# A change to a kernel

A Trainium2 kernel in raw Bass. Each change is traced through the code before it is run; then its result is given, and at the end why.

## The inputs

From the reference program:

~~~python
D_MODEL = 1024
BATCH = 1
SEQ = 256
DEPTH = 2
PLE_DIM = 256
GRID_W = 64
NA_HEADS = 8
NA_HEAD_DIM = 64
NA_ROWS = 8
NA_COLS = 16
NA_BAND = 2 * NA_COLS
NA_NCB = GRID_W // NA_COLS
NA_WIDTH = NA_HEADS * NA_HEAD_DIM
MLA_HEADS = 8
MLA_NOPE = 64
MLA_ROPE = 32
MLA_V = 64
MLA_Q_LORA = 768
MLA_KV_LORA = 256
MLA_WIDTH = MLA_HEADS * MLA_V
ROPE_THETA = 10000.0
Q_BLOCK = 128
N_IN = 3 * NA_WIDTH + MLA_Q_LORA + MLA_KV_LORA + MLA_ROPE + 2 * D_MODEL
D_FF = 2816
N_EXPERTS = 8
TOP_K = 2
D_FF_EXPERT = 3584
N_DENSE = (DEPTH + 1) // 2
N_MOE = DEPTH // 2
DEEPNORM_ALPHA = (2 * DEPTH) ** 0.25
DEEPNORM_BETA = (8 * DEPTH) ** -0.25
LN_EPS = 1e-5
RMS_EPS = 1e-6
MASK_VALUE = -1e30
DEPTH_2 = 1
HEAD_DIM = 64
N_HEADS_A = 4
N_HEADS_C = 4
N_HEADS_D = 4
CONV_CH = 4 * HEAD_DIM
CONV_K = 3
MIX_WIDTH = (N_HEADS_A + N_HEADS_C + N_HEADS_D) * HEAD_DIM + CONV_CH
N_GROUPS = MIX_WIDTH // HEAD_DIM
BLOCK = 128
CMP_LEN = 32
CMP_STRIDE = 16
CMP_HIDDEN = 256
SEL_BLOCK = 64
N_SELECT = 16
def setup_inputs(seed=0):
    out = dict(first_inputs(seed))
    for name, value in second_inputs(seed + 1).items():
        if name != "x":
            out[name + "_2"] = value
    return out
def setup_inputs(seed=0):
    import zlib
    import numpy as np
    out = dict(_drawn_inputs(seed))
    spreads = {}
    factors = {'b_gate': 8.0,
     'q_norm_g': 8.0,
     'w_uq': 2.714,
     'kv_norm_g': 8.0,
     'na_rpb': 8.0,
     'moe_b_router': 3.648,
     'b_gate_2': 8.0,
     'g_q_nsa_2': 8.0,
     'g_k_cmp_2': 8.0,
     'g_k_slc_2': 8.0,
     'g_k_win_2': 8.0,
     'pe_k_cmp_2': 7.783,
     'g_q_dil_2': 8.0,
     'g_k_dil_2': 8.0,
     'g_out_2': 3.729,
     'g_ffn_2': 4.663}
    for name, (base, spread) in spreads.items():
        noise = np.random.default_rng([zlib.crc32(name.encode()), seed]).standard_normal(out[name].shape)
        drawn = base * np.exp(spread * noise) if base else spread * noise
        out[name] = jnp.asarray(drawn.astype(out[name].dtype))
    for name, factor in factors.items():
        out[name] = (out[name] * factor).astype(out[name].dtype)
    return out
~~~

## The kernel

This version passes the check below. Parts that the changes do not touch are left out, as marked.

~~~python
from contextlib import ExitStack
import numpy as np
import concourse.bass as bass
from concourse import mybir
from concourse.alu_op_type import AluOpType as ALU
F32 = mybir.dt.float32
F32R = mybir.dt.float32r
I32 = mybir.dt.int32
U32 = mybir.dt.uint32
ACT = mybir.ActivationFunctionType
AX_X = mybir.AxisListType.X
P = 128
SEQ = 256
QT = SEQ // P
D = 1024
DT = D // P
LAYERS = 2
HD = 64
ALPHA = (2 * LAYERS) ** 0.25
# ... lines 20 to 26 left out
QLT, KVLT = Q_LORA // P, KV_LORA // P
# ... lines 28 to 32 left out
NOPE_TILES, ROPE_TILES = MLA_H * NOPE // P, MLA_H * ROPE // P
LAYER_D = QLT + KVLT + 4 + 1 + NOPE_TILES + 2
# ... lines 35 to 37 left out
FT = FF // P
EXPERTS, FFE = 8, 3584
# ... lines 40 to 58 left out
SLOPES_A, SLOPES_D = SLOPES[0::2], SLOPES[1::2]
SLOTS, SLOT = 7, 4096
# ... lines 61 to 67 left out
        for _ in range(2):
# ... lines 69 to 82 left out
MOE_ORDER = moe_order()
# ... lines 84 to 87 left out
SHORTS = 6
# ... lines 89 to 102 left out
    out, at = {}, 0
# ... lines 104 to 114 left out
def shape_constants():
# ... lines 116 to 157 left out
    put2("dist_cmp", np.where(dc >= 0, dc, far))
    put2("vis_cmp", dc >= 0)
# ... lines 160 to 166 stand in the diff
        def sb(name, shape, dt=F32):
            base_of[name] = -(-nc.sbuf_base // 32) * 32
            return ctx.enter_context(nc.sbuf_tensor(name, shape, dt))
        def parts(name, of, shape, first=0):
            return nc.alloc_sbuf_tensor_at(name, shape, F32R, offset=base_of[of] + 4 * first)
        def sem(name):
            return ctx.enter_context(nc.semaphore(name))
# ... lines 174 to 176 left out
        work = sb("work", [P, DT, SEQ])
# ... lines 178 to 183 left out
        std = sb("std", [P, 2, SEQ])
# ... lines 185 to 198 left out
        def tiles(ap, n):
            return ap.rearrange("p (t s) -> p t s", t=n)
        def const(name):
            return consts[:, slice(*CONST_AT[name])]
        def param(name):
            return params[:, slice(*PARAM_AT[name])]
        ring_lo = [parts(f"weights_rest{i}", "weight_ring", [P, SLOT], SLOT * i) for i in range(SLOTS)]
        q_na, k_na, v_na, v_mla = [tiles(a, n) for a, n in zip(cut(arena_gate, [1024] * 4), (4, 4, QT, QT))]
# ... lines 207 to 212 stand in the diff
        q_nope, q_rope, k_nope, k_rope = cut(arena_mla, [NOPE_TILES * SEQ, ROPE_TILES * SEQ, NOPE_TILES * SEQ, SEQ])
        q_nope, q_rope, k_nope = tiles(q_nope, NOPE_TILES), tiles(q_rope, ROPE_TILES), tiles(k_nope, NOPE_TILES)
        o_na, o_mla = [tiles(a, 4) for a in cut(arena_o, [1024, 1024])]
# ... lines 216 to 224 left out
        ff_w = [parts(f"ffn_weights_short{b}", "arena_gate", [P, 2048], 2048 * (1 - b)) for b in range(2)]
# ... lines 226 to 279 left out
        act_ps = [ctx.enter_context(nc.psum_tensor(f"act_ps{i}", [P, 512], F32)) for i in range(2)]
        dve_ps = [ctx.enter_context(nc.psum_tensor(f"dve_ps{i}", [P, 512], F32)) for i in range(2)]
        job_ps = [ctx.enter_context(nc.psum_tensor(f"job_ps{i}", [P, 512], F32)) for i in range(4)]
        score_ps, turn_ps, out_ps = job_ps[0:2], job_ps[2], job_ps[3]
        acc_ps = job_ps
# ... lines 285 to 293 left out
        dve_tile_ready, dve_tile_done = sem("dve_tile_ready"), sem("dve_tile_done")
        down_used = sem("down_used")
# ... lines 296 to 299 left out
        merged_short, merged_split = sem("merged_short"), sem("merged_split")
        act_w_short, pool_w_short, dve_w_short = sem("act_w_short"), sem("pool_w_short"), sem("dve_w_short")
# ... lines 302 to 312 stand in the diff
        scores_ready, max_ready, exp_done = sem("scores_ready"), sem("max_ready"), sem("exp_done")
        probs_ready, probsT_ready, probsT_copied = sem("probs_ready"), sem("probsT_ready"), sem("probsT_copied")
# ... lines 315 to 323 left out
        last_y, last_scattered, turn_added = [sem(f"last_y{i}") for i in range(2)], sem("last_scattered"), sem("turn_added")
# ... lines 325 to 336 left out
        group_normed, mix_ready, x_mixed = sem("group_normed"), sem("mix_ready"), sem("x_mixed")
        x_mixed_squared = sem("x_mixed_squared")
        out_ready, out_stored = sem("out_ready"), sem("out_stored")
        def panel(w, c0, c1):
            return w[:, c0:c1].rearrange("(k p) n -> p k n", p=P)
        def halves(src):
            k, n = src.shape[1], src.shape[2]
            def dmas(slot):
                dst = slot[:, 0:k * n].rearrange("p (k n) -> p k n", k=k)
                h = k // 2
                return [(dst[:, 0:h, :], src[:, 0:h, :]), (dst[:, h:k, :], src[:, h:k, :])]
            return dmas
# ... lines 349 to 353 left out
        def two_panels(w, c0):
            return pair_block(w, w, c0 // 256, c0 // 256 + 1)
# ... lines 356 to 358 left out
        def ple_block(l):
            def dmas(slot):
                return [(tiles(slot[:, 0:2 * D], 2), panel(t["w_ple"][l], 0, D)),
                        (tiles(slot[:, 2 * D:2 * D + 2 * SEQ], 2),
                         t["p"][l].rearrange("(k p) s -> p k s", p=P))]
            return dmas
        def ffn_plan(w1, w3, w2, f_tiles):
            return [(pair_block(w1, w3, i, i), "AADD") if kind == "pair" else
                    (down_block(w2, i, f_tiles), "W" * (min(4, f_tiles - 4 * i) // 2)) for kind, i in ffn_order(f_tiles)]
# ... lines 368 to 380 left out
        def layer_plan(l):
            w = t["w_in"][l]
            out = [(halves(panel(w, COL_LAT + c0, COL_LAT + c1)), "D" * ((c1 - c0) // P)) for c0, c1 in lat_blocks(l)]
            out += [(two_panels(w, COL_Q), "AAAA"), (two_panels(w, COL_K), "DDDD"), (None, "AA"),
                    (halves(panel(w, COL_ROPE, COL_ROPE + P)), "D"), (two_panels(w, COL_V), "AA"),
                    (halves(panel(t["w_uq"][l], 0, 384)), "AAA"), (halves(panel(t["w_uq"][l], 384, 768)), "AAA"),
# ... lines 387 to 394 stand in the diff
            if not l:
                out += [(None, "AAAA")]
# ... lines 397 to 414 left out
        for i, what in enumerate(("DDAAA", "AA", "AA", "AAAA", "AA", "AA")):
# ... lines 416 to 419 left out
        ffn_first.append(loads_of(plan))
        plan += [(None, "A")] + ffn_plan(t["w_gate_2"], t["w_up_2"], t["w_down_2"], FFT2)
        blocks, n, tiles_before = [], Counts(), []
# ... lines 423 to 434 stand in the diff
            units = []
# ... lines 436 to 442 stand in the diff
            units = []
# ... lines 444 to 449 left out
        def layer_unit_split(l, i):
            if i in POOL_UNITS:
                return pool_w_split, len(POOL_UNITS) * l + POOL_UNITS.index(i) + 1
            return dve_w_split, len(DVE_UNITS) * l + DVE_UNITS.index(i) + 1
# ... lines 454 to 497 left out
        block = ctx.enter_context(nc.Block())
# ... lines 499 to 558 left out
        def _(pool):
# ... lines 560 to 570 left out
            for l in range(LAYERS):
# ... lines 572 to 575 left out
                for i in POOL_UNITS:
                    block, c, _ = units[i]
                    half = slice(c * 2048, (c + 1) * 2048)
                    if i >= 2:
                        pool.wait_ge(*weights_landed(block))
                        pool.wait_ge(*units[i - 2][2])
                        nc.gpsimd.tensor_copy(ff_w[i % 2][:, :], ring[:, block % SLOTS, half]).then_inc(pool_w_short, 1)
# ... lines 583 to 585 left out
                    nc.gpsimd.tensor_tensor(ring_lo[block % SLOTS][:, half], ring[:, block % SLOTS, half], ff_w[i % 2][:, :],
# ... lines 587 to 593 stand in the diff
                for i in range(QT):
                    pool.wait_ge(moe_unit_done, (base + EXPERTS - 1) * UNITS + ROWS_FETCHED[i] - SHORTS)
                    pool.wait_ge(y_stored, 16 * ((EXPERTS - 1) * (turn + 1) + 1))
                    pool.wait_ge(x_rows_turned, base + EXPERTS)
# ... lines 598 to 629 left out
            def step(ins):
                nonlocal steps
                steps += 1
                ins.then_inc(conv_step, 1)
                pool.wait_ge(conv_step, steps)
# ... lines 635 to 648 left out
        def _(pe):
# ... lines 650 to 662 left out
            def dve_bank():
                i = n.d
                n.d += 1
                if i >= 2:
                    pe.wait_ge(dve_tile_done, i - 1)
                return dve_ps[i % 2]
            def product(out, lhs, rhs, first=True, last=True, after=None):
                for k in range(len(lhs)):
                    if after:
                        pe.wait_ge(*after(k))
                    m = nc.tensor.matmul(out, lhs[k], rhs[k], start=first and k == 0, stop=last and k == len(lhs) - 1)
                return m
            def cols(w, c0, c1):
                return [w[:, k, c0:c1] for k in range(w.shape[1])]
            def feature_tiles(what, w, rhs, tile=P, after=None):
                for j in range(w.shape[2] // tile):
                    out = act_bank() if what == "A" else dve_bank()
                    m = product(out[0:tile, 0:SEQ], cols(w, j * tile, (j + 1) * tile), rhs, after=after if j == 0 else None)
                    m.then_inc(act_tile_ready if what == "A" else dve_tile_ready, 1)
            def k_tiles(a, k=DT):
# ... lines 683 to 703 stand in the diff
                            m.then_inc(rows_turned, 1)
            def normed_x(k):
                return lambda i: (x_ready, DT * (k - 1) + i + 1)
            def attention(first, pairs, fill):
                def scores(p):
                    two = jobs[2 * p:2 * p + 2]
                    if p >= 1:
                        pe.wait_ge(exp_done, 2 * p)
                    if two[0]["normed"]:
                        pe.wait_ge(*two[0]["normed"])
# ... lines 714 to 737 left out
                def values(p):
                    two = jobs[2 * p:2 * p + 2]
# ... lines 740 to 745 left out
                            m = nc.tensor.matmul(out_ps[j["at"], p % 2 * SEQ:(p % 2 + 1) * SEQ], j["v"][i], probsT[0:ks, b, i, :],
                                                 start=i == 0, stop=i == tiles_k - 1)
# ... lines 748 to 758 left out
            def split_product(out, w, at, x_parts, after=None):
                short, rest = w
                for k in range(DT):
                    if after:
                        pe.wait_ge(*after(k))
                    for i, (a, x_part) in enumerate(((short, 0), (short, 1), (rest, 0))):
# ... lines 765 to 778 stand in the diff
                    block, c, _ = layer_units(l)[i]
                    pe.wait_ge(*layer_unit_split(l, i))
                    short, rest = tiles(ff_w[i % 2][:, :], 4), tiles(ring_lo[block % SLOTS][:, c * 2048:(c + 1) * 2048], 4)
                    if c == 0:
                        banks = [act_bank(), act_bank()]
                    for r, bank in enumerate(banks):
                        for k in range(4):
                            if i < 6 and r == 0:
                                pe.wait_ge(*after(4 * c + k))
# ... lines 788 to 802 left out
                            m = nc.tensor.transpose(bank[:, k * P:(k + 1) * P], x[:, 4 * half + k, i * P:(i + 1) * P], const("ident"))
                        m.then_inc(act_tile_ready, 1)
            def swiglu(f_tiles, after, by_rows=False):
                units = ffn_units(f_tiles, n)
                for u, (kind, block, c, pair, _) in enumerate(units):
                    pe.wait_ge(ffn_w_split, n.unit + u + 1)
                    half = slice(c * 2048, (c + 1) * 2048)
                    short, rest = ff_w[u % 2][:, :], ring_lo[block % SLOTS][:, half]
                    if kind == "w2":
                        pe.wait_ge(ffn_h_ready, n.pair + pair + 1)
                        short, rest = tiles(short, 2), tiles(rest, 2)
# ... lines 814 to 904 left out
                            m = nc.tensor.transpose(job_ps[0][0:CAP, i * P:(i + 1) * P], pick_gate[:, i, :], const("ident"))
# ... lines 906 to 938 left out
            for l in range(LAYERS):
                xs = k_tiles(x)
                for i, (c0, c1) in enumerate(lat_blocks(l)):
                    feature_tiles("D", weights(DT, c1 - c0, landed=l + i > 0), xs,
                                  after=None if i else normed_x(2 * l) if l else first_pieces)
# ... lines 944 to 958 left out
                norm_sum(const("ones"), k_tiles(z, QLT))
# ... lines 960 to 976 left out
                    feature_tiles("A", weights(QLT, 384), k_tiles(lat, QLT))
# ... lines 978 to 985 left out
                nc.tensor.matmul(dve_bank()[:, 0:SEQ], const("turn"), k_unturned, start=True, stop=True)\
                    .then_inc(dve_tile_ready, 1)
                heads_w = []
                def heads_tiles(o, j0, j1):
                    for j in range(j0, j1):
                        product(dve_bank()[:, 0:SEQ], cols(heads_w[-1], j * P, (j + 1) * P), k_tiles(o, 4)).then_inc(dve_tile_ready, 1)
                def beside_pair(p):
                    if p < layer_pairs:
                        if p % 2 == 0:
                            heads_w.append(weights(DT, 512))
                        for j in (2 * p, 2 * p + 1):
                            product(act_bank()[:, 0:SEQ], cols(heads_w[-1], j % 4 * P, (j % 4 + 1) * P), xs).then_inc(act_tile_ready, 1)
# ... lines 998 to 1002 left out
                heads_tiles(o_na, 2, DT)
# ... lines 1004 to 1011 stand in the diff
                def embedding(j0, j1):
                    for j in range(j0, j1):
# ... lines 1014 to 1033 stand in the diff
                        pe.wait_ge(sel_ready, 1)
                        bank = dve_bank()
                        nc.tensor.matmul(bank[:, 0:8], const("before"), sel[:, 0, 0:EXPERTS], start=True, stop=True)
                        product(bank[:, 8:16], [const("ones"), const("before")], [sel[:, i, 0:EXPERTS] for i in range(QT)])
                        product(bank[:, 16:24], [const("ones")] * QT, [sel[:, i, 0:EXPERTS] for i in range(QT)])\
                            .then_inc(dve_tile_ready, 1)
                    ple_rows(l, lambda k: (ffn_x_split, DT * l + k + 1), places)
                    pe.wait_ge(overflow_ready, 1)
                    more = pe.value_load(overflow[0:1, 0:1], min_val=0, max_val=1)
                    experts(0)
# ... lines 1044 to 1050 stand in the diff
                c0 = sum(COL2[other][1] for other in IN2_ORDER[i][:IN2_ORDER[i].index(name)])
                return [w[:, k, c0:c0 + COL2[name][1]] for k in range(DT)]
            def two_tiles(bank, lhs, ready, after=None):
                for j in range(2):
                    m = product(bank[:, j * SEQ:(j + 1) * SEQ], [a[:, j * P:(j + 1) * P] for a in lhs], zs, after=None if j else after)
                m.then_inc(ready, 1)
# ... lines 1057 to 1061 left out
            def head_mean_of(squares, count, ready=None):
                bank = act_bank()
                if ready:
                    pe.wait_ge(*ready)
# ... lines 1066 to 1083 left out
            def stick_scores():
                pe.wait_ge(act_tile_done, conv_inputs - 3)
                for pair in range(2):
                    banks = [dve_bank(), dve_bank()]
# ... lines 1088 to 1201 left out
        def _(act):
            n = Counts()
            def ready():
                i = n.a
                n.a += 1
                act.wait_ge(act_tile_ready, i + 1)
                return act_ps[i % 2]
# ... lines 1209 to 1211 left out
            def square(out, src, done, width=None):
                nc.scalar.activation(out, src, ACT.Square).then_inc(done, 1)
            def logs_and_exps():
                nc.scalar.preload_act_table_set("natural_log_exp_and_others")
            def inverse_root_of_sum(two, scale, eps, done):
# ... lines 1217 to 1245 stand in the diff
                def exp(a):
                    j = jobs[a]
# ... lines 1248 to 1251 left out
                    for i in range(QT):
                        src = (score_ps[a % 2][:, i * SEQ:(i + 1) * SEQ] if j["kind"] == "mla"
# ... lines 1254 to 1349 left out
            d_tiles = 0
            for l in range(LAYERS):
# ... lines 1352 to 1368 left out
                def gate_tiles(p):
                    for s in (2 * p, 2 * p + 1):
                        read(gates[s // DT][:, s % DT, :], ACT.Identity, bias=param("b_gate")[:, l * 16 + s:l * 16 + s + 1])
                attention(layer_pairs * l, layer_pairs, gate_tiles)
# ... lines 1373 to 1378 stand in the diff
                    act.wait_ge(*weights_landed(block))
                    nc.scalar.activation(ff_w[i % 2][:, :], ring[:, block % SLOTS, c * 2048:(c + 1) * 2048], ACT.Copy)\
                        .then_inc(act_w_short, 1)
# ... lines 1382 to 1393 stand in the diff
                    for j in range(4):
# ... lines 1395 to 1400 left out
                    d_tiles = d_ln + FT
                else:
# ... lines 1403 to 1408 left out
                    nc.scalar.activation(z_rows, x_tok, ACT.Copy, scale=ALPHA).then_inc(rows_scaled, 1)
                    for j in range(4):
# ... lines 1411 to 1414 left out
                        if j == 3:
                            act.wait_ge(*layer_units(l)[6][2])
# ... lines 1417 to 1426 left out
                    with act.If(more > 0):
# ... lines 1428 to 1440 stand in the diff
            def rooted(a, done):
                act.wait_ge(act_tile_done, n.a)
                nc.scalar.activation(a, a, ACT.Exp, scale=-0.5).then_inc(done, 1)
# ... lines 1444 to 1448 left out
            act.wait_ge(dve_tile_ready, d_tiles + 1)
            square(flat(sq_q), dve_ps[d_tiles % 2][:, :], head_squares_ready)
            act.wait_ge(dve_tile_ready, d_tiles + 2)
# ... lines 1452 to 1461 left out
            def stick_logs(pair):
# ... lines 1463 to 1465 left out
                part = slice(4 * pair, 4 * pair + 4)
# ... lines 1467 to 1471 left out
            def stick_exp(pair):
                act.wait_ge(dve_tile_done, d_stick + 6 + 2 * pair)
                part = slice(4 * pair, 4 * pair + 4)
# ... lines 1475 to 1540 left out
        def _(dve):
            n = Counts()
            V = nc.vector
            def ready():
                i = n.d
                n.d += 1
                dve.wait_ge(dve_tile_ready, i + 1)
                return dve_ps[i % 2]
            def step(ins):
                n.step += 1
                ins.then_inc(dve_step, 1)
# ... lines 1552 to 1592 stand in the diff
                    V.tensor_copy(ff_x[0][:, j, :], x[:, j, :]).then_inc(ffn_x_short, 1)
                if j >= 1:
                    dve.wait_ge(ffn_x_short, DT * l + j)
                    V.tensor_tensor(ff_x[1][:, j - 1, :], x[:, j - 1, :], ff_x[0][:, j - 1, :], ALU.subtract)\
                        .then_inc(ffn_x_split, 1)
# ... lines 1598 to 1601 left out
            def attention(first, pairs, between=None, fill=None):
                def maxima(a):
# ... lines 1604 to 1609 left out
                    if j["kind"] == "far":
                        if a == LAYERS * layer_jobs:
                            dve.wait_ge(const2_loaded, 32)
                        step(V.scalar_tensor_tensor(probs[:, b, :, 0:ks], j["bias"], -j["slope"],
                                                    tiles(bank[:, :], QT)[:, :, 0:ks], ALU.mult, ALU.add))
                        src = probs[:, b, :, 0:ks]
                    else:
                        src = tiles(bank[:, :], QT)
# ... lines 1618 to 1671 left out
            def act_tiles(k):
                a_tiles[0] += k
                dve.wait_ge(act_tile_done, a_tiles[0])
# ... lines 1675 to 1685 left out
            def split_layer_w(l, i):
                units = layer_units(l)
                block, c, _ = units[i]
                dve.wait_ge(*weights_landed(block))
                dve.wait_ge(*units[i - 2][2])
                half = slice(c * 2048, (c + 1) * 2048)
                V.tensor_copy(ff_w[i % 2][:, :], ring[:, block % SLOTS, half]).then_inc(dve_w_short, 1)
                dve.wait_ge(dve_w_short, layer_unit_split(l, i)[1])
                V.tensor_tensor(ring_lo[block % SLOTS][:, half], ring[:, block % SLOTS, half], ff_w[i % 2][:, :], ALU.subtract)\
                    .then_inc(dve_w_split, 1)
# ... lines 1696 to 1830 left out
            for l in range(LAYERS):
# ... lines 1832 to 1885 left out
                def merged_first(j):
                    dve.wait_ge(dve_tile_done, merged_at + j + 1)
                    V.tensor_copy(merged_parts[0][:, j, :], merged[:, j, :]).then_inc(merged_short, 1)
                def merged_rest(j):
                    dve.wait_ge(merged_short, DT * l + j + 1)
                    V.tensor_tensor(merged_parts[1][:, j, :], merged[:, j, :], merged_parts[0][:, j, :], ALU.subtract)\
                        .then_inc(merged_split, 1)
                for j in range(DT):
                    step(V.tensor_tensor(tmp[:, j % 2, :], ready()[:, 0:SEQ], gates[1][:, j, :], ALU.mult))
                    V.tensor_tensor(merged[:, j, :], merged[:, j, :], tmp[:, j % 2, :], ALU.add).then_inc(dve_tile_done, 1)
# ... lines 1896 to 1898 left out
                        merged_rest(j - 2)
# ... lines 1900 to 1912 stand in the diff
                    step(V.reciprocal(route[:, 4:6], route[:, 4:6]))
                    step(V.tensor_tensor(route[:, 6:8], route[:, 4:6], route[:, 2:4], ALU.mult))
                    expert_of, by_k = route[:, 8:12].rearrange("p (t n) -> p n t", n=2), lambda a: tiles(a, 2)
# ... lines 1916 to 1921 left out
                def embedded_gated(b):
                    i, half = b % 2, slice(b // 2 * 512, (b // 2 + 1) * 512)
                    step(V.tensor_tensor(embedded[i][:, half], embedded[i][:, half], ple_gates[l][:, i, half], ALU.mult))
                    return V.tensor_tensor(z_rows[:, i, half], z_rows[:, i, half], embedded[i][:, half], ALU.add)
                if l == 0:
# ... lines 1927 to 1944 stand in the diff
                    dve.wait_ge(rows_scaled, 1)
                    for b in range(4):
                        act_tiles(1)
# ... lines 1948 to 1955 left out
                else:
# ... lines 1957 to 1959 left out
                    with dve.If(more > 0):
                        for turn in range(1, PASSES):
                            dve.wait_ge(y_summed, QT * turn)
                            for b in range(4):
                                dve.wait_ge(last_scattered, 4 * (turn - 1) + b + 1)
                                V.tensor_tensor(z[:, 2 * b:2 * b + 2, :], z[:, 2 * b:2 * b + 2, :], tiles(acc_ps[b][:, :], 2),
                                                ALU.add).then_inc(turn_added, 1)
                            dve.wait_ge(turn_added, 4 * turn)
                            V.tensor_scalar(last_place, last_place, -float(CAP), None, ALU.add).then_inc(place_moved, 1)
                            dve.wait_ge(place_moved, turn)
                            experts(turn)
# ... lines 1971 to 1980 stand in the diff
                at = slice((LAYERS - 1) * DT + j, (LAYERS - 1) * DT + j + 1)
                V.tensor_scalar(x[:, j, :], (dve_ps + job_ps[0:2])[j // 2][:, j % 2 * SEQ:(j % 2 + 1) * SEQ], param("ln2_g")[:, at],
                                param("ln2_b")[:, at], ALU.mult, ALU.add).then_inc(x_ready, 1)
            V.tensor_scalar(g_q8[:, 0:1], param("g_q_nsa"), HD ** -0.5, None, ALU.mult)
            step(V.tensor_scalar(g_q8[:, 1:2], param("g_q_dil"), HD ** -0.5, None, ALU.mult))
# ... lines 1986 to 1992 left out
            by_gain(qa, tiles(bank[:, :], 2), g_q8[:, 0:1], sq_q).then_inc(dve_tile_done, 1)
            bank = ready()
            dve.wait_ge(head_roots_ready, 2)
            by_gain(kk[:, 0, :], bank[:, 0:SEQ], param("g_k_direct"), sq_kk).then_inc(dve_tile_done, 1)
# ... lines 1997 to 1999 left out
            def windows():
                dve.wait_ge(cmp_swapped, 32)
                for of_v, win, pe_name in ((0, win_k, "pe_k"), (1, win_v, "pe_v")):
                    for half, r in enumerate((lower, upper)):
                        src = cmp_in[:, (half + of_v) % 2, :]
# ... lines 2005 to 2009 left out
            def stick_soft_of(pair):
                dve.wait_ge(stick_log, pair + 1)
                part = slice(4 * pair, 4 * pair + 4)
# ... lines 2013 to 2146 left out
~~~

## The check

Each version is built for the chip and then run in the instruction-level simulator with its race detector on. The run must end, and the outputs must be finite and agree with the reference within bounds. A version can fail by a data race, a semaphore race, a deadlock, NaN or inf, wrong values, a read of memory that it has not written, or a refusal by the build. The simulator fills memory that was never written with NaN and refuses most reads of bytes that still belong to an earlier tile.

## Change 1, to the kernel above

~~~diff
--- before.py
+++ after.py
@@ -160,7 +160,7 @@
     return c, c2
 class Counts:
     def __init__(self):
-        self.a = self.d = self.w = self.m = self.block = self.unit = self.pair = self.step = self.norm = 0
+        self.a = self.d = self.w = self.m = self.u = self.block = self.unit = self.pair = self.step = 0
 def build(nc, t):
     with ExitStack() as ctx:
         base_of = {}
@@ -207,6 +207,7 @@
         ple_gates = [tiles(arena_mla[:, 2048 * l:2048 * (l + 1)], QT) for l in range(LAYERS)]
         embedded = [a[:, :, :, :].rearrange("p b t s -> p (b t s)") for a in (probs, probsT)]
         z_rows = z[:, :, :].rearrange("p t s -> p (t s)").rearrange("p (t d) -> p t d", t=QT)
+        alpha_ident = std[:, 0, 0:P]
         row_stats, row_mean, row_log, row_root = cut(tmp[:, 1, 0:32], [24, 4, 2, 2])
         merged_parts = [parts("merged_short", "arena_mla", [P, DT, SEQ]), parts("merged_rest", "arena_mla", [P, DT, SEQ], 2048)]
         gates = [work, z]
@@ -302,11 +303,11 @@
         pool_w_split, dve_w_split = sem("pool_w_split"), sem("dve_w_split")
         ffn_h_short, ffn_h_ready = sem("ffn_h_short"), sem("ffn_h_ready")
         act_step, dve_step = sem("act_step"), sem("dve_step")
-        norm_root_ready, lat_root_ready = sem("norm_root_ready"), sem("lat_root_ready")
+        lat_root_ready = sem("lat_root_ready")
         rows_normed, rows_turned, row_spread, row_logs, row_roots = (
-            sem("rows_normed"), sem("rows_turned"), sem("row_spread"), sem("row_logs"), sem("row_roots"))
+            [sem(f"rows_normed{i}") for i in range(QT)], sem("rows_turned"), sem("row_spread"), sem("row_logs"), sem("row_roots"))
         acc_ready, ple_unit_used, rows_scaled = sem("acc_ready"), sem("ple_unit_used"), sem("rows_scaled")
-        centred, squares_ready, scaled, x_ready = sem("centred"), sem("squares_ready"), sem("scaled"), sem("x_ready")
+        merged_unit_used, alpha_ready, x_ready = sem("merged_unit_used"), sem("alpha_ready"), sem("x_ready")
         z_ready, latents_ready, rms_ready, x_squared = sem("z_ready"), sem("latents_ready"), sem("rms_ready"), sem("x_squared")
         head_squares_ready, head_roots_ready, group_squared, group_roots_ready = (
             sem("head_squares_ready"), sem("head_roots_ready"), sem("group_squared"), sem("group_roots_ready"))
@@ -387,8 +388,8 @@
                     (halves(panel(t["w_ukv"][l], 0, 1024)), "D" * NOPE_TILES + "DAA"), (None, "D")]
             out += [(halves(panel(w, COL_GATE + 512 * i, COL_GATE + 512 * (i + 1))), "AAAA") for i in range(4)]
             out += [(halves(panel(t["w_na_o"][l], 0, D)), "D" * DT), (halves(panel(t["w_mla_o"][l], 0, D)), "D" * DT)]
-            out += [(two_panels(t["w_out"][l], 512 * i), "DDDD") for i in range(2)]
-            out += [(None, "D"), (ple_block(l), "A" * 5)]
+            out += [(halves(panel(t["w_out"][l], 512 * i, 512 * (i + 1))), "UU") for i in range(2)]
+            out += [(ple_block(l), "AAAA")]
             if l:
                 out += [(None, "D" + "A" * 4)]
             out += [(halves(panel(t["w_ple_gate"][l], 512 * i, 512 * (i + 1))), "AA") for i in range(2)]
@@ -423,12 +424,12 @@
         for at, (dmas, what) in enumerate(plan):
             if dmas:
                 tiles_before.append((n.a, n.d))
-            n.a, n.d, n.w, n.m = [at + what.count(kind) for at, kind in zip((n.a, n.d, n.w, n.m), "ADWM")]
+            n.a, n.d, n.w, n.m, n.u = [at + what.count(kind) for at, kind in zip((n.a, n.d, n.w, n.m, n.u), "ADWMU")]
             if at == router_at:
                 x_tok_at = n.a
             if dmas:
                 blocks.append((dmas, {"A": (act_tile_ready, n.a), "D": (dve_tile_ready, n.d),
-                                      "W": (down_used, n.w), "M": (mix_ready, n.m)}[what[-1]]))
+                                      "W": (down_used, n.w), "M": (mix_ready, n.m), "U": (merged_unit_used, n.u)}[what[-1]]))
         total = n
         conv_inputs = tiles_before[first_in2 + len(IN2_ORDER)][0]
         def layer_units(l):
@@ -436,7 +437,7 @@
             for i in range(8):
                 block, c = ple_block_at[l] + (i // 2 - 2 if i < 4 else i // 2 - 1), i % 2
                 a, d = tiles_before[block]
-                units.append((block, c, (dve_tile_ready, d + 2 * (c + 1)) if i < 4 else
+                units.append((block, c, (merged_unit_used, 4 * l + i + 1) if i < 4 else
                               (act_tile_ready, a + 2) if c else (ple_unit_used, 2 * l + i // 2 - 1)))
             return units
         def in_units(l):
@@ -587,7 +588,7 @@
                                             ALU.subtract).then_inc(pool_w_split, 1)
                 if l < LAYERS - 1:
                     mask_bias(l + 1)
-                    pool.wait_ge(dve_tile_done, LAYER_D + 3 * DT)
+                    pool.wait_ge(merged_unit_used, 4)
                     nc.gpsimd.memset(clear_rows, 0.0).then_inc(rows_clear, 1)
             def experts(turn):
                 base = EXPERTS * turn
@@ -683,21 +684,13 @@
                 return [a[:, i, :] for i in range(k)]
             def token_tiles(a, i, k=DT):
                 return [a[:, j, i * P:(i + 1) * P] for j in range(k)]
-            def last_tiles(count):
-                base = n.d - count
-                return lambda k: (dve_tile_done, base + k + 1)
             def norm_sum(matrix, src, after=None):
                 product(act_bank()[:, 0:SEQ], [matrix] * len(src), src, after=after).then_inc(act_tile_ready, 1)
-            def layer_norm(l, after, fill=None):
-                product(dve_bank()[:, 0:SEQ], [const("ones")] * DT, k_tiles(z), after=after).then_inc(dve_tile_ready, 1)
-                if fill:
-                    fill()
-                norm_sum(const("ones"), k_tiles(work), lambda i: (squares_ready, 4 * l + i // 2 + 1))
-            def turn_rows(l, banks):
+            def turn_rows(norm, banks):
                 for i in range(QT):
                     for j in range(DT):
                         if j % 4 == 0:
-                            pe.wait_ge(rows_normed, 4 * l + 2 * i + j // 4 + 1)
+                            pe.wait_ge(rows_normed[i], 2 * norm + j // 4 + 1)
                         m = nc.tensor.transpose(banks[j // 2][:, j % 2 * SEQ + i * P:j % 2 * SEQ + (i + 1) * P],
                                                 z_rows[:, i, j * P:(j + 1) * P], const("ident"))
                         if i == QT - 1 and j % 2:
@@ -765,14 +758,27 @@
                         m = nc.tensor.matmul(out, a[:, k, at], x_parts[x_part][:, k, :], start=(k == i == 0),
                                              stop=(k == DT - 1 and i == 2))
                 return m
-            def merged_tiles(l, after):
-                for i in range(4):
-                    block, c, _ = layer_units(l)[i]
-                    pe.wait_ge(*layer_unit_split(l, i))
-                    w = tiles(ff_w[i % 2][:, :], DT), tiles(ring_lo[block % SLOTS][:, c * 2048:(c + 1) * 2048], DT)
-                    for j in range(2):
-                        split_product(dve_bank()[:, 0:SEQ], w, slice(j * P, (j + 1) * P), merged_parts,
-                                      after if i == j == 0 else None).then_inc(dve_tile_ready, 1)
+            def residual_rows(l):
+                pe.wait_ge(alpha_ready, l + 1)
+                for b in range(4):
+                    for j in range(4):
+                        nc.tensor.matmul(acc_ps[b][:, j * P:(j + 1) * P], x[:, b % 2 * 4 + j, b // 2 * P:(b // 2 + 1) * P],
+                                         alpha_ident, start=j == 0, stop=False, skip_group_check=True)
+            def merged_rows(l, after):
+                for u in range(4):
+                    block, c, _ = layer_units(l)[u]
+                    pe.wait_ge(*layer_unit_split(l, u))
+                    short, rest = tiles(ff_w[u % 2][:, :], 4), tiles(ring_lo[block % SLOTS][:, c * 2048:(c + 1) * 2048], 4)
+                    for i in range(QT):
+                        for k in range(4):
+                            if u < 2 and i == 0:
+                                pe.wait_ge(*after(4 * c + k))
+                            for p, (a, w) in enumerate(((0, short), (1, short), (0, rest))):
+                                m = nc.tensor.matmul(acc_ps[2 * i + u // 2][:, :], merged_parts[a][:, 4 * c + k, i * P:(i + 1) * P], w[:, k, :],
+                                                     start=False, stop=(c == 1 and k == 3 and p == 2), skip_group_check=True)
+                        if u == 3 and i == 0:
+                            m.then_inc(acc_ready, 1)
+                    m.then_inc(merged_unit_used, 1)
                 n.block += 2
             def ple_rows(l, after, beside=None):
                 for i in range(4, 8):
@@ -1004,8 +1010,8 @@
                 heads_w.append(weights(4, D))
                 pe.wait_ge(out_copied, layer_pairs * (l + 1))
                 heads_tiles(o_mla, 0, DT)
-                merged_tiles(l, lambda k: (merged_split, DT * l + k + 1))
-                after = last_tiles(DT)
+                residual_rows(l)
+                merged_rows(l, lambda k: (merged_split, DT * l + k + 1))
                 i = n.block
                 w_ple = weights(2, D)
                 p_l = tiles(ring[:, i % SLOTS, 2 * D:2 * D + 2 * SEQ], 2)
@@ -1014,20 +1020,22 @@
                         half = slice(j // 2 * 512, (j // 2 + 1) * 512)
                         product(act_bank()[:, :], token_tiles(p_l, j % 2, 2), [w_ple[:, k, half] for k in range(2)])\
                             .then_inc(act_tile_ready, 1)
-                layer_norm(l, after, lambda: embedding(0, 1))
-                embedding(1, 4)
+                embedding(0, 2)
+                pe.wait_ge(dve_tile_done, n.d)
+                turn_rows(2 * l, dve_ps + job_ps[0:2])
+                embedding(2, 4)
                 if l == 0:
                     ple_rows(l, lambda k: (ffn_x_split, k + 1))
                     turn_x(l)
                     swiglu(FT, None, by_rows=True)
                     pe.wait_ge(act_tile_done, n.a)
-                    turn_rows(l, act_ps + job_ps[0:2])
+                    turn_rows(2 * l + 1, act_ps + job_ps[0:2])
                 else:
+                    pe.wait_ge(x_ready, DT * (2 * l + 1))
                     bank = dve_bank()
                     for i in range(QT):
                         m = product(bank[:, 8 * i:8 * i + 8], token_tiles(x, i),
-                                    [param("router_w")[:, 8 * k:8 * k + 8] for k in range(DT)],
-                                    after=normed_x(2 * l + 1) if i == 0 else None)
+                                    [param("router_w")[:, 8 * k:8 * k + 8] for k in range(DT)])
                     m.then_inc(dve_tile_ready, 1)
                     turn_x(l)
                     def places():
@@ -1044,7 +1052,7 @@
                     with pe.If(more > 0):
                         for turn in range(1, PASSES):
                             experts(turn)
-                    turn_rows(l, dve_ps + job_ps[0:2])
+                    turn_rows(2 * l + 1, dve_ps + job_ps[0:2])
             norm_sum(const("ones"), k_tiles(work), lambda k: (x_squared, k + 1))
             zs = k_tiles(z)
             def in2_cols(w, i, name):
@@ -1217,29 +1225,19 @@
                 read(two[:, 0, :], ACT.Ln, bias=const(eps), scale=scale)
                 act.wait_ge(act_tile_done, n.a)
                 nc.scalar.activation(two[:, 1, :], two[:, 0, :], ACT.Exp, scale=-0.5).then_inc(done, 1)
-            def layer_norm(l, last_centred, beside, after_root):
-                logs_and_exps()
-                for b in range(4):
-                    if b < 3:
-                        act.wait_ge(centred, 3 * l + b + 1)
-                    else:
-                        act.wait_ge(dve_tile_done, last_centred)
-                    square(work[:, 2 * b:2 * b + 2, :], z[:, 2 * b:2 * b + 2, :], squares_ready)
-                inverse_root_of_sum(std, 1.0 / D, "ln_eps", norm_root_ready)
-                after_root()
-                for j in range(DT):
-                    act.wait_ge(scaled, DT * l + j + 1)
-                    shift = param("ln1_b")[:, l * DT + j:l * DT + j + 1]
-                    nc.scalar.activation(x[:, j, :], z[:, j, :], ACT.Identity, bias=shift).then_inc(x_ready, 1)
-                    beside(j)
-            def rows_root(l):
-                logs_and_exps()
+            def rows_root(norm):
                 for i in range(QT):
-                    act.wait_ge(row_spread, QT * l + i + 1)
+                    act.wait_ge(row_spread, QT * norm + i + 1)
                     nc.scalar.activation(row_log[:, i:i + 1], row_mean[:, 2 * i + 1:2 * i + 2], ACT.Ln, bias=const("ln_eps"))\
                         .then_inc(row_logs, 1)
-                    act.wait_ge(row_logs, QT * l + i + 1)
+                    act.wait_ge(row_logs, QT * norm + i + 1)
                     nc.scalar.activation(row_root[:, i:i + 1], row_log[:, i:i + 1], ACT.Exp, scale=-0.5).then_inc(row_roots, 1)
+            def normed_x(l, which, j, banks):
+                if j % 2 == 0:
+                    act.wait_ge(rows_turned, 4 * (2 * l + which - 1) + j // 2 + 1)
+                at = slice(l * DT + j, l * DT + j + 1)
+                nc.scalar.activation(x[:, j, :], banks[j // 2][:, j % 2 * SEQ:(j % 2 + 1) * SEQ], ACT.Identity,
+                                     bias=param(f"ln{which}_b")[:, at], scale=param(f"ln{which}_g")[:, at]).then_inc(x_ready, 1)
             def inverse_root(out, **kw):
                 read(out, ACT.Ln, bias=const("rms_eps")[kw.get("rows", slice(0, P)), :], **kw)
             def attention(first, pairs, fill):
@@ -1373,6 +1371,7 @@
                 act.wait_ge(act_tile_done, n.a)
                 for g in gates:
                     nc.scalar.activation(g[:, :, :], g[:, :, :], ACT.Sigmoid).then_inc(merge_gates_ready, 1)
+                nc.scalar.activation(alpha_ident, const("ident"), ACT.Copy, scale=ALPHA).then_inc(alpha_ready, 1)
                 units = layer_units(l)
                 def short_w(i):
                     block, c, _ = units[i]
@@ -1382,12 +1381,18 @@
                 act.wait_ge(pv_ready, layer_pairs * (l + 1))
                 for i in range(2):
                     short_w(i)
-                d_ln = d_tiles + LAYER_D + 3 * DT + 1
+                d_ln = d_tiles + LAYER_D + 2 * DT
                 def embedding(*js):
                     for j in js:
                         read(embedded[j % 2][:, j // 2 * 512:(j // 2 + 1) * 512], ACT.Copy, width=512)
-                embedding(0)
-                layer_norm(l, d_ln, lambda j: embedding(*{1: (2,), 4: (3,)}.get(j, ())), lambda: embedding(1))
+                logs_and_exps()
+                rows_root(2 * l)
+                embedding(0, 1)
+                for j in range(DT):
+                    normed_x(l, 1, j, dve_ps + job_ps[0:2])
+                    if j == 5:
+                        embedding(2)
+                embedding(3)
                 def gate_rows(j):
                     read(ple_gates[l][:, j % 2, j // 2 * 512:(j // 2 + 1) * 512], ACT.Sigmoid, width=512)
                 if l == 0:
@@ -1428,13 +1433,11 @@
                         for turn in range(1, PASSES):
                             experts(turn)
                     d_tiles = d_ln + 2
-                rows_root(l)
+                logs_and_exps()
+                rows_root(2 * l + 1)
                 for j in range(DT):
                     if l == 0:
-                        if j % 2 == 0:
-                            act.wait_ge(rows_turned, j // 2 + 1)
-                        nc.scalar.activation(x[:, j, :], (act_ps + job_ps[0:2])[j // 2][:, j % 2 * SEQ:(j % 2 + 1) * SEQ], ACT.Identity,
-                                             bias=param("ln2_b")[:, j:j + 1], scale=param("ln2_g")[:, j:j + 1]).then_inc(x_ready, 1)
+                        normed_x(l, 2, j, act_ps + job_ps[0:2])
                     else:
                         act.wait_ge(x_ready, DT * (2 * LAYERS - 1) + j + 1)
                         square(work[:, j, :], x[:, j, :], x_squared)
@@ -1552,41 +1555,41 @@
                 dve.wait_ge(dve_step, n.step)
             def copy(out, rows=slice(0, P), width=SEQ):
                 V.tensor_copy(out, ready()[rows, 0:width]).then_inc(dve_tile_done, 1)
-            def per_tile(a, count):
-                return a.unsqueeze(1).to_broadcast([P, count, SEQ])
-            def layer_norm(l):
-                bank = ready()
+            def row_part(b):
+                return z_rows[:, b // 2, b % 2 * 512:(b % 2 + 1) * 512]
+            def row_spread_of(b, src):
+                m = V.bn_stats(row_stats[:, 6 * b:6 * b + 6], src)
+                if b % 2:
+                    step(m)
+                    V.bn_aggr(row_mean[:, b - 1:b + 1], row_stats[:, 6 * b - 6:6 * b + 6]).then_inc(row_spread, 1)
+            def rows_normalised(norm, i, src):
+                dve.wait_ge(row_roots, QT * norm + i + 1)
+                for b in (2 * i, 2 * i + 1):
+                    V.tensor_scalar(row_part(b), src(b), row_mean[:, 2 * i:2 * i + 1], row_root[:, i:i + 1], ALU.subtract, ALU.mult)\
+                        .then_inc(rows_normed[i], 1)
+            def second_norm(l, summed):
                 for b in range(4):
-                    two = z[:, 2 * b:2 * b + 2, :]
-                    V.scalar_tensor_tensor(two, per_tile(bank[:, 0:SEQ], 2), -1.0 / D, two, ALU.mult, ALU.add)\
-                        .then_inc(dve_tile_done if b == 3 else centred, 1)
-                act_tiles(2)
-                dve.wait_ge(norm_root_ready, l + 1)
-                for j in range(DT):
-                    i = l * DT + j
-                    V.scalar_tensor_tensor(z[:, j, :], z[:, j, :], param("ln1_g")[:, i:i + 1], std[:, 1, :], ALU.mult, ALU.mult)\
-                        .then_inc(scaled, 1)
-                    if j >= 2:
-                        split_x(l, j - 2)
-                split_x(l, DT - 2)
-                split_x(l, DT - 1)
-                split_x(l, DT)
-            def rows_norm(l, summed):
+                    dve.wait_ge(*summed(b))
+                    V.tensor_tensor(row_part(b), row_part(b), acc_ps[b][:, :], ALU.add).then_inc(z_ready, 1)
+                    dve.wait_ge(z_ready, 4 * l + b + 1)
+                    row_spread_of(b, row_part(b))
                 for i in range(QT):
-                    for b in (2 * i, 2 * i + 1):
-                        dve.wait_ge(*summed(b))
-                        part = z_rows[:, i, b % 2 * 512:(b % 2 + 1) * 512]
-                        V.tensor_tensor(part, part, acc_ps[b][:, :], ALU.add).then_inc(z_ready, 1)
-                    for b in (2 * i, 2 * i + 1):
-                        dve.wait_ge(z_ready, 4 * l + b + 1)
-                        m = V.bn_stats(row_stats[:, 6 * b:6 * b + 6], z_rows[:, i, b % 2 * 512:(b % 2 + 1) * 512])
-                    step(m)
-                    V.bn_aggr(row_mean[:, 2 * i:2 * i + 2], row_stats[:, 12 * i:12 * i + 12]).then_inc(row_spread, 1)
-                    dve.wait_ge(row_roots, QT * l + i + 1)
-                    for b in (2 * i, 2 * i + 1):
-                        part = z_rows[:, i, b % 2 * 512:(b % 2 + 1) * 512]
-                        V.tensor_scalar(part, part, row_mean[:, 2 * i:2 * i + 1], row_root[:, i:i + 1], ALU.subtract, ALU.mult)\
-                            .then_inc(rows_normed, 1)
+                    rows_normalised(2 * l + 1, i, row_part)
+            def first_norm(l):
+                def bank(b):
+                    return acc_ps[b][:, :]
+                dve.wait_ge(merged_unit_used, 4 * l + 2)
+                row_spread_of(0, bank(0))
+                row_spread_of(2, bank(2))
+                split_layer_w(l, 4)
+                dve.wait_ge(acc_ready, 4 * l + 1)
+                row_spread_of(1, bank(1))
+                rows_normalised(2 * l, 0, bank)
+                dve.wait_ge(merged_unit_used, 4 * l + 4)
+                row_spread_of(3, bank(3))
+                rows_normalised(2 * l, 1, bank)
+                for j in range(DT + 1):
+                    split_x(l, j)
             def split_x(l, j):
                 if j < DT:
                     dve.wait_ge(x_ready, 2 * DT * l + j + 1)
@@ -1900,13 +1903,9 @@
                 merged_first(DT - 1)
                 merged_rest(DT - 2)
                 merged_rest(DT - 1)
-                for j in range(DT):
-                    V.scalar_tensor_tensor(z[:, j, :], x[:, j, :], ALPHA, ready()[:, 0:SEQ], ALU.mult, ALU.add)\
-                        .then_inc(dve_tile_done, 1)
-                    if j in (1, 3, 5):
-                        split_layer_w(l, 2 + j // 2)
-                dve.wait_ge(dve_tile_done, n.d)
-                layer_norm(l)
+                split_layer_w(l, 2)
+                split_layer_w(l, 3)
+                first_norm(l)
                 def token_gates():
                     dve.wait_ge(exp_gap, 1)
                     step(V.tensor_scalar(route[:, 4:6], route[:, 2:4], 1.0, None, ALU.add))
@@ -1927,18 +1926,18 @@
                     for i in (6, 7):
                         split_layer_w(l, i)
                     at = counts(ffn_first[0])
-                    at.a += 3 + 4 + 4
+                    at.a += 4 + 4 + 4
                     units = ffn_units(FT, at)
                     dve.wait_ge(*layer_units(l)[6][2])
                     split_w(units, 0)
                     dve.wait_ge(*layer_units(l)[7][2])
                     split_w(units, 1)
-                    act_tiles(3 + 4 + 4)
+                    act_tiles(4 + 4 + 4)
                     for b in range(4):
                         m = embedded_gated(b)
                     step(m)
                 else:
-                    act_tiles(3)
+                    act_tiles(4)
                     router()
                     split_layer_w(l, 6)
                     split_layer_w(l, 7)
@@ -1971,10 +1970,10 @@
                         dve.wait_ge(last_scattered, 4 * PASSES)
                         dve.wait_ge(y_summed, QT * PASSES)
                 if l == 0:
-                    rows_norm(l, lambda b: (acc_ready, b + 1) if b < 3 else (down_used, n.w))
+                    second_norm(l, lambda b: (acc_ready, b + 2) if b < 3 else (down_used, n.w))
                 else:
                     dve.wait_ge(y_summed, QT)
-                    rows_norm(l, lambda b: (last_scattered, b + 1))
+                    second_norm(l, lambda b: (last_scattered, b + 1))
             for j in range(DT):
                 if j % 2 == 0:
                     dve.wait_ge(rows_turned, 4 * (LAYERS - 1) + j // 2 + 1)
~~~

### Trace

1. Hunks in order.
 - `Counts`: gains `u`, loses `norm`.
 - `alpha_ident = std[:, 0, 0:P]`: a view of `std`.
 - Semaphores: four leave (`norm_root_ready`, `centred`, `squares_ready`, `scaled`); `merged_unit_used` and `alpha_ready` arrive; `rows_normed` becomes two.
 - Layer plan: `w_out` blocks become `halves`, "UU"; the ple block becomes "AAAA"; one "D" goes.
 - Plan counting: kind U releases on `merged_unit_used`.
 - `layer_units`: units 0 to 3 are released by `merged_unit_used`.
 - Pool: the wait before `memset(clear_rows)`.
 - PE helpers: old `layer_norm` goes; `turn_rows(norm, banks)`.
 - PE: `residual_rows` and `merged_rows` into `acc_ps` (`job_ps[0..3]`).
 - PE main: `turn_rows` runs twice a layer; the router waits on `x_ready`.
 - ACT: `rows_root(norm)`, `normed_x`, `alpha_ident`, `d_ln`, embedding order.
 - DVE: `first_norm`, `second_norm`, `rows_normalised`; `split_layer_w` moved; `act_tiles` counts.
 - DVE tail: calls `second_norm`; the final x loop is context only.

2. Plan counts. Old D in this part was 8 tiles plus 1 for the mean; both go, and `d_ln` drops from `LAYER_D + 3 * DT + 1` to `LAYER_D + 2 * DT`, which is 9 fewer. Old A was 5 (four embeddings and one norm sum); now 4. On DVE the old waits were `act_tiles(2)` then 3 (layer 1) or 3+4+4 (layer 0); now 4 or 4+4+4. Both sums fall by one. U counts 2 per block and 4 per layer, matching one increment per unit. These agree.

3. Residual. `matmul(acc_ps[b][:, j*P:...], x[:, b%2*4+j, b//2*P:...], alpha_ident, start=j==0)` gives out[token, feature] = ALPHA·x for token tile b//2 and feature tile b%2*4+j. Does `start` only at j=0 lose columns? The Trainium skill says a first matmul clears the has-written bits of the whole bank, so j=1..3 overwrite their own columns and set bits. `merged_rows` with `start=False` then adds. Unit u holds columns 512·(u//2) and k tiles 4c..4c+3, in line with `halves` of `[P, 8, 512]` cut at 2048; the target is bank `2*i + u//2`. Trips: u=0 writes banks 0 and 2; u=1 finishes them; u=2 and u=3 use banks 1 and 3. Correct.

4. Who writes `alpha_ident` first? ACT does: `nc.scalar.activation(alpha_ident, const("ident"), ACT.Copy, scale=ALPHA).then_inc(alpha_ready, 1)`. PE waits `alpha_ready, l + 1`. x is overwritten only by `normed_x` after `rows_turned`, which PE increments after the residual matmuls in program order. Closed.

5. Can the bank reads collide? DVE waits `merged_unit_used, 4*l + 2`, then reads banks 0 and 2 while PE writes 1 and 3. After `acc_ready, 4*l + 1` (u=3, i=0, bank 1 finished) it reads bank 1 while PE writes bank 3. Bank 3 is read after `merged_unit_used, 4*l + 4`. `acc_ready`: layer 0 gives 1, the feed-forward then gives 2, 3, 4 as `(acc_ready, b + 2)` for b<3 expects, and layer 1 expects 5. Consistent with three increments there, whose lines are left out.

6. Is there a cycle? DVE `split_layer_w(l, 2)` waits for unit 0 and `split_layer_w(l, 3)` for unit 1; PE u=0 and u=1 need `merged_split` up to 8, which DVE issued earlier. `split_layer_w(l, 4)` waits for unit 2, whose split is already done. `row_roots` comes from ACT `rows_root(2 * l)`, which precedes ACT's embedding reads. PE embeddings 0 and 1 use the two act banks; 2 and 3 come after `turn_rows`, by which time ACT has passed `embedding(0, 1)`. `normed_x` for j=6 and 7 needs only `turn_rows`. No cycle.

7. First `turn_rows(2*l, dve_ps + job_ps[0:2])`. Transposes at j=4..7 write `job_ps[0]` and `job_ps[1]`, which are `acc_ps[0]` and `acc_ps[1]`. Before j=4 PE waits `rows_normed[0] >= 2*norm + 2`, so both DVE reads of banks 0 and 1 are complete. DVE's remaining reads are banks 2 and 3, which PE does not write. `pe.wait_ge(dve_tile_done, n.d)` clears the two dve banks. Row statistics sit in `tmp[:, 1, 0:32]`; the last merge read of `tmp` is covered by the `dve_tile_done` wait in `merged_first(DT - 1)`. Closed.

8. Now count `rows_turned`. `if i == QT - 1 and j % 2:` increments it for j=1, 3, 5, 7, so 4 per call. Calls by norm:
 - norm 0 (layer 0, first): 1..4
 - norm 1 (layer 0, second): 5..8
 - norm 2 (layer 1, first): 9..12
 - norm 3 (layer 1, second): 13..16

 Before the change there were only two calls, 1..4 and 5..8. Waiters: ACT's `normed_x` uses `4 * (2 * l + which - 1) + j // 2 + 1`: (0,1) gives 1..4, (0,2) gives 5..8, (1,1) gives 9..12. All match.

9. What does the DVE loop after the layers wait for? It is context in the last hunk: `dve.wait_ge(rows_turned, 4 * (LAYERS - 1) + j // 2 + 1)`. With LAYERS = 2, j=0 waits for 5, j=2 for 6, j=4 for 7, j=6 for 8. It should follow norm 3, values 13 to 16. Values 5..8 were reached at the end of layer 0, and by now the count stands at 12. All four waits pass at once.

10. Does some other wait order the read? DVE's previous instructions are `rows_normalised(3, 1, row_part)`, which increment `rows_normed[1]`. PE's `turn_rows(3, dve_ps + job_ps[0:2])` must wait for exactly those: j=0 of i=1 needs `rows_normed[1] >= 7`, j=4 needs 8. `rows_turned` is the only signal from these transposes back to DVE. DVE goes on to `V.tensor_scalar(x[:, j, :], (dve_ps + job_ps[0:2])[j // 2]..., ...)`: j=0 reads columns 0..255 of `dve_ps[0]`, while PE still has to write columns 128..255 of that bank. The same holds for `dve_ps[1]`, `job_ps[0]` and `job_ps[1]`.

11. Consequence. A PE write and a DVE read of one PSUM bank are unordered; the Trainium skill says two engines on the same bank and quadrant at once raise a collision, not a stall. The early read also leaves stale halves in x, which ACT then squares. Nothing there hangs, since `x_ready` still counts up.

12. Remaining places. `second_norm` keeps `z_ready` at 4 per layer, and `bn_aggr` still follows a `step`. ACT writes `z_rows` from `x_tok` only after its `rows_turned` waits. Pool's `merged_unit_used, 4` follows PE's last reads of `merged_parts`; the definition of `clear_rows` is left out.

13. Weighing. The plan, residual, bank and semaphore counts agree, apart from the final DVE wait, left at 5..8 when the turn count now runs to 16. That fault holds on every schedule, because the count is 12 before the last turn begins. Wrong values would follow, but the unordered PSUM access comes first. The forecast is a data race between PE's last transposes and DVE's final x writes.

Verdict before the run: it fails with a data race (chance of passing: 3 in 100).

### Result

The version failed with a data race.

~~~text
PsumBankConflict: PSUM bank conflict (core 0): DVE READ(dve_ps0) and the earlier PE WRITE(dve_ps0) both use PSUM bank 2, partitions 0-31, and nothing orders them: the earlier instruction is PE instruction #7689 and engine DVE is only synchronized with PE instructions through #7687.
Prior Instruction I-7578 :  PE Matmult out=[dt.float32@dve_ps0_set+256:[[512, 128], [1, 128]]] in=[dt.float32@consts_sb_set:[[1499, 128], [1, 128]], dt.float32@pre_norm_set+128:[[2048, 128], [1, 128]]] start_tensor_calc=True stop_tensor_calc=True is_transpose=True tile_size=(128, 128) tile_position=(0, 0) 
Current Instruction I-13706 : DVE TensorScalarPtr wait:S[rows_turned]>=5 out=[dt.float32@residual_set:[[2048, 128], [1, 256]]] in=[dt.float32@dve_ps0_set:[[512, 128], [1, 256]], dt.float32@params_sb_set+88:[[263, 128], [1, 1]], dt.float32@params_sb_set+104:[[263, 128], [1, 1]]] op0=AluOpType.mult reverse0=False op1=AluOpType.add reverse1=False apply_transpose=False is_tensor_scalar_addr=False is_scalar_tensor_tensor=False is_tensor_tensor_scan=False negate_second_output=False  update:S[x_ready]++1
~~~

## Trying a fix

Steps 9 and 10 found this fault: I-13706 is the final DVE loop's j=0 read of dve_ps0 with S[rows_turned]>=5, a count that layer 0's second norm reached, and I-7578 is a transpose into columns 256 bytes or elements on of norm 3's turn. The wait has to follow norm 3, counts 13 to 16.

~~~diff
--- before.py
+++ after.py
@@ -1977,5 +1977,5 @@
             for j in range(DT):
                 if j % 2 == 0:
-                    dve.wait_ge(rows_turned, 4 * (LAYERS - 1) + j // 2 + 1)
+                    dve.wait_ge(rows_turned, 4 * (2 * LAYERS - 1) + j // 2 + 1)
                 at = slice((LAYERS - 1) * DT + j, (LAYERS - 1) * DT + j + 1)
                 V.tensor_scalar(x[:, j, :], (dve_ps + job_ps[0:2])[j // 2][:, j % 2 * SEQ:(j % 2 + 1) * SEQ], param("ln2_g")[:, at],
~~~

With LAYERS = 2 the four waits become 13, 14, 15 and 16, the counts that norm 3's last transposes into each bank give, so each read follows both token halves of its bank. PE reaches 16 without anything from this loop, so no cycle arises. The other printed waits on rows_turned already count two turns a layer. What remains is a second fault after this point or in left-out lines, such as a count or a reuse of std or of an act bank. Chance of passing: 85 in 100.

The patched version passed the check.

The run confirms that the final reads are ordered after the last transposes; the patched version was not run on a chip. The patch cures the fault: the waits in the final DVE loop ask for the last turn's counts. It gives up only the overlap that was the fault and no part of the change. No other printed wait needs the mend. In the cause, "256 bytes or elements" is settled by the message: its access patterns count float32 elements, so the write starts at column 256.

## Why change 1 failed

The Trainium skill's PSUM page gives the deciding rule: two engines on one bank and quadrant at once collide even at disjoint columns, and a colliding reader mostly gets wrong data. Before the change `turn_rows` ran once per layer, so the final thresholds were exactly the last call's increments and kept the reads behind it. A chip would be at risk too: the early read can also copy into x bank columns that the transposes have not yet written. Not run on a chip.

The trace in hindsight. The forecast was right, by the real cause. Steps 8, 9 and 10 decided it, and they hold.

Step 6 is false in "by which time ACT has passed `embedding(0, 1)`". `turn_rows` waits on `rows_normed`, which needs `row_roots`, and ACT issues those before the embedding reads. PE can therefore finish turning first. Reuse of the act banks rests on `act_bank`, whose lines are left out. Step 6 is also too narrow in "needs only `turn_rows`": ACT runs `embedding(2)` before `normed_x` for j=6 and 7, so these also come behind PE's third embedding, which PE issues after `turn_rows`. Step 4's "overwritten only by `normed_x`" leaves out DVE's final loop, which writes x as well.

The patched version differs from the failing one only in the final wait, so in the simulator the residual, bank and plan-count doubts of steps 2 to 7 raised no fault.

To carry over. When a change calls a semaphore-incrementing routine more often, recount every absolute wait on that semaphore, including waits in unchanged lines after the loop: a threshold already reached by earlier calls does not order the waiter behind the later ones.
